# A change to a kernel

A Trainium2 kernel in Tile for eight cores. Each change is traced through the code before it is run; then its result is given, and at the end why.

## The inputs

From the reference program:

~~~python
D_MODEL = 1024
BATCH = 1
SEQ = 1024
DEPTH = 1
CHUNK = 64
N_MEM = 256
MEM_HEADS = 4
MEM_HEAD_DIM = D_MODEL // MEM_HEADS
MIX_WIDTH = D_MODEL
HG_WIDTH = MIX_WIDTH // 2
HG_HEADS = 4
HG_HEAD_DIM = HG_WIDTH // HG_HEADS
SB_WIDTH = MIX_WIDTH - HG_WIDTH
SB_HEADS = 8
SB_HEAD_DIM = SB_WIDTH // SB_HEADS
SB_BLOCK = 128
D_FF = 2816
IN_COLS = 4 * HG_WIDTH + 3 * SB_WIDTH
EPS = 1e-6
kernel_name = "hybrid_hgrn2_stickbreaking_macaron_layer"
_drawn_inputs = setup_float32
def setup_float32(seed: int = 0) -> dict:
    key = jax.random.key(0)
    ks = jax.random.split(key, 24)
    f32 = jnp.float32
    def w(k, shape, fan_in, gain=1.0):
        return (jax.random.normal(k, shape, f32) * (gain * fan_in ** -0.5)).astype(f32)
    def norm_gain(k, shape):
        return (1.0 + 0.02 * jax.random.normal(k, shape, f32)).astype(f32)
    return {
        "x": jax.random.normal(ks[0], (BATCH, SEQ, D_MODEL), f32),
        "mem": jax.random.normal(ks[1], (BATCH, N_MEM, D_MODEL), f32),
        "ffn1_norm": norm_gain(ks[2], (DEPTH, D_MODEL)),
        "ffn1_w_gu": w(ks[3], (DEPTH, D_MODEL, 2 * D_FF), D_MODEL),
        "ffn1_w_down": w(ks[4], (DEPTH, D_FF, D_MODEL), D_FF),
        "mix_norm": norm_gain(ks[5], (DEPTH, D_MODEL)),
        "w_in": w(ks[6], (DEPTH, D_MODEL, IN_COLS), D_MODEL),
        "hg_lb_raw": (0.5 * jax.random.normal(ks[7], (DEPTH + 1, HG_WIDTH), f32)).astype(f32),
        "hg_gnorm": norm_gain(ks[8], (DEPTH, HG_WIDTH)),
        "sb_gnorm": norm_gain(ks[9], (DEPTH, SB_WIDTH)),
        "w_out": w(ks[10], (DEPTH, MIX_WIDTH, D_MODEL), MIX_WIDTH),
        "mem_q_norm": norm_gain(ks[11], (DEPTH, D_MODEL)),
        "mem_kv_norm": norm_gain(ks[12], (DEPTH, D_MODEL)),
        "mem_w_q": w(ks[13], (DEPTH, D_MODEL, D_MODEL), D_MODEL),
        "mem_w_kv": w(ks[14], (DEPTH, D_MODEL, 2 * D_MODEL), D_MODEL),
        "mem_w_o": w(ks[15], (DEPTH, D_MODEL, D_MODEL), D_MODEL),
        "ffn2_norm": norm_gain(ks[16], (DEPTH, D_MODEL)),
        "ffn2_w_gu": w(ks[17], (DEPTH, D_MODEL, 2 * D_FF), D_MODEL),
        "ffn2_w_down": w(ks[18], (DEPTH, D_FF, D_MODEL), D_FF),
        "final_norm": norm_gain(ks[19], (D_MODEL,)),
    }
def setup_float32(seed=0):
    import zlib
    import numpy as np
    out = dict(_drawn_inputs(seed))
    spreads = {}
    factors = {'ffn1_norm': 5.357,
     'mix_norm': 2.816,
     'hg_gnorm': 8.0,
     'sb_gnorm': 14.311,
     'mem_q_norm': 8.0,
     'mem_kv_norm': 8.0,
     'ffn2_norm': 8.0,
     'final_norm': 8.052}
    for name, (base, spread) in spreads.items():
        noise = np.random.default_rng([zlib.crc32(name.encode()), seed]).standard_normal(out[name].shape)
        drawn = base * np.exp(spread * noise) if base else spread * noise
        out[name] = __import__('jax').numpy.asarray(drawn.astype(out[name].dtype))
    for name, factor in factors.items():
        out[name] = (out[name] * factor).astype(out[name].dtype)
    return out
def setup_inputs():
    return {k: jnp.asarray(v).astype(jnp.bfloat16) for k, v in setup_float32(0).items()}
~~~

## The kernel

This version passes the check below. Parts that the changes do not touch are left out, as marked.

~~~python
from concourse import mybir
import concourse.bass as bass
from concourse.masks import make_identity
BF = mybir.dt.bfloat16
F32 = mybir.dt.float32
H = mybir.dt.float16
A = mybir.ActivationFunctionType
ALU = mybir.AluOpType
AX = mybir.AxisListType
ET = mybir.EngineType
ALL = [list(range(8))]
EPS = 1e-6
RC = 63488
R2 = RC + 15872
R3 = R2 + 49152
E0 = 33792
# ... lines 17 to 19 left out
def kernel(tc, ins, outs):
    nc = tc.nc
    with (
        tc.sbuf_pool(name="P", bufs=1) as P,
        tc.sbuf_pool(name="R", bufs=1) as R,
# ... lines 25 to 31 stand in the diff
    V, S, G, T = nc.vector, nc.scalar, nc.gpsimd, nc.tensor
    pid = nc.sync.partition_id()
    flight = []
    def rt(shape, dt, off, name):
        return R.tile(shape, dt, name=name, offset=off)
    def mm():
        return PSM.tile([128, 512], F32, name="mm")
    def acc():
        return PSA.tile([128, 512], F32, name="acc")
    def trp(dt=H):
        return PST.tile([128, 8, 128], dt, name="tr")
    def load(o, i):
        ins_ = nc.sync.dma_start(out=o, in_=i)
        if len(flight) >= IN_FLIGHT:
            tc.add_manual_dep(ins_.ins, flight[-IN_FLIGHT].ins.name,
# ... lines 47 to 50 left out
    def copy(eng, o, i):
        if eng is S:
            S.activation(o, i, A.Copy)
        else:
            eng.tensor_copy(o, i)
    def bc(ap, n):
        return ap.unsqueeze(2).to_broadcast([ap.shape[0], ap.shape[1], n])
    def mid_bc(ap, n, m):
        return ap.unsqueeze(1).to_broadcast([ap.shape[0], n, m])
    def bcast(cc, dst, src, sem, kind="rearrange", pattern="R p S f -> S p R f"):
        cc.remote_dma_broadcast_einops(dst[:], src[:], remote_sem=sem, **{kind: pattern})
    r1 = rt([128, 8, 256], H, RC, "r1")
    r2 = rt([128, 8, 96], H, RC + 4096, "r2")
    qT = rt([64, 8, 128], H, RC + 5632, "qT")
    kT = rt([64, 8, 128], H, RC + 7680, "kT")
    vr = rt([128, 8, 64], H, RC + 9728, "vr")
    fr = rt([128, 8, 128], H, RC + 10752, "fr")
    qr = rt([128, 8, 128], H, RC + 12800, "qr")
    ir = rt([128, 8, 64], H, RC + 14848, "ir")
# ... lines 70 to 76 stand in the diff
    wg1h = wg1[:].bitcast(H)
    wgv = ins["ffn1_w_gu"][0].rearrange("(k p) (two c) -> p k two c", p=128, two=2)
# ... lines 79 to 84 stand in the diff
            load(wg1[:, ks, 256 * two:256 * two + 256], wgv[:, ks, two, bass.ds(pid * 256, 256)])
    for t in range(1, 8):
        load(xs[t][:], x3[t])
    for two in range(2):
# ... lines 89 to 94 stand in the diff
    V.tensor_copy(ident_h[:], ident[:])
    onesf = P.tile([128, 128], F32, name="onesf")
    V.memset(onesf[:], 1.0)
# ... lines 98 to 101 left out
    def pow_rstd(dst):
        V.tensor_scalar(dst, dst, 1.0 / 1024, EPS, op0=ALU.mult, op1=ALU.add)
        G.tensor_tensor(dst, dst, mhalf[:, 0:dst.shape[1]], op=ALU.pow)
    vps = trp(BF)
    T.transpose(vps[:, 0, 0:8], vrow[0:8, :], ident[0:8, 0:8])
# ... lines 107 to 123 stand in the diff
            xt = rt([128, 8, 128], BF, 16384 + 2048 * t, f"xT{t}")
            ps = trp(BF)
            for k in range(8):
                T.transpose(ps[:, k, :], xs[t][:, k * 128:(k + 1) * 128], ident[:])
            copy(V, xt[:], ps[:])
            xT.append(xt)
        def gate_up(t, a, c0, w):
            ps = mm()
            for k in range(8):
                T.matmul(ps[:, 0:2 * w], xT[t][:, k, :], wg1h[:, k, c0:c0 + 2 * w], start=(k == 0), stop=(k == 7))
            so = (t % 2) * 256
            S.activation(sil[:, so:so + w], ps[:, 0:w], A.Silu, scale=ss1[:, t:t + 1])
# ... lines 136 to 180 stand in the diff
        mT = rt([128, 8, 256], H, 53760, "mT")
        wd1 = []
        wdv = ins["ffn1_w_down"][0].rearrange("(n two p) c -> n p two c", p=128, two=2)
        for n in range(11):
            w = rt([128, 2, 1024], BF, R2 + 4096 * n, f"wd1_{n}")
# ... lines 186 to 188 left out
            if n == 1:
# ... lines 190 to 192 left out
                wkvv = ins["mem_w_kv"][0].rearrange("(k p) (two c) -> p k two c", p=128, two=2)
                for two in range(2):
                    load(wkv[:, :, two, :], wkvv[:, :, two, bass.ds(pid * 128, 128)])
            if n == 8:
                xown = P.tile([128, 1024], BF, name="xr0")
# ... lines 198 to 220 stand in the diff
            T.matmul(ps[:, 0:256], wkv[:, k, 0, :], mT[:, k, :], start=(k == 0), stop=(k == 7))
        S.activation(kvs[:, 0:256], ps[:, 0:256], A.Copy)
        for n in range(2):
            ps = mm()
# ... lines 225 to 230 stand in the diff
        r2f = r2[:].rearrange("p r f -> p (r f)")
        def transposes(dst, src, c0, n, eng):
            ps = trp()
# ... lines 234 to 256 stand in the diff
                pow_rstd(dst)
# ... lines 258 to 304 stand in the diff
                V.tensor_tensor(d4[:, :, hh, :], psv[p0], mid_bc(rbf[p0], 4, 128), op=ALU.mult)
        def proj_N(n, dst):
            ps = mm()
# ... lines 308 to 318 stand in the diff
        V.tensor_tensor(lbw[:, 0:1], vt[:, 44:45], vt[:, 45:46], op=ALU.subtract)
        V.tensor_scalar(lbw[:, 1:2], lbw[:, 0:1], 40.0, -40.0, op0=ALU.min, op1=ALU.max)
        e = rt([128, 1024], F32, 18432, "e")
        L1 = rt([128, 1024], F32, 22528, "L1")
        L2 = rt([128, 1024], F32, 26624, "L2")
        B = rt([128, 1024], F32, 30720, "B")
        S.activation(lbw[:, 2:3], lbw[:, 1:2], A.Exp)
        S.activation(lbw[:, 3:4], lbw[:, 2:3], A.Ln, bias=1.0)
        V.tensor_tensor(lbw[:, 4:5], lbw[:, 1:2], lbw[:, 3:4], op=ALU.subtract)
        S.activation(lbw[:, 5:6], lbw[:, 4:5], A.Exp)
        frf = fr[:].rearrange("p r t -> p (r t)")
        qrf = qr[:].rearrange("p r t -> p (r t)")
        V.tensor_scalar(frf, frf, -1.0, 44.0, op0=ALU.mult, op1=ALU.min)
# ... lines 332 to 373 stand in the diff
        load(ghg[:], ins["hg_gnorm"][0].partition_broadcast(128))
        wout = rt([128, 8, 1024], BF, R2, "wout")
        wmq = rt([128, 8, 1024], BF, R2 + 16384, "wmq")
        wmo = rt([128, 8, 1024], BF, R2 + 32768, "wmo")
        for w, n in ((wout, "w_out"), (wmq, "mem_w_q"), (wmo, "mem_w_o")):
# ... lines 379 to 383 left out
        def load_wg2(b):
            w = rt([128, 2, 8, 352], BF, R3 + 11264 * b if b < 5 else 11264 * (b - 5), f"wg2_{b}")
            for two in range(2):
                for kh in range(2):
                    load(w[:, two, 4 * kh:4 * kh + 4, :], wg2v[:, 4 * kh:4 * kh + 4, two, b, :])
# ... lines 389 to 395 stand in the diff
        off.append(off[-1])
        sp = rt([128, 4608], H, 0, "sp")
        sw = rt([128, 4608], H, 9216, "sw")
        qTn = rt([64, 1024], H, 32768, "qTn")
        qTf = qT[:].rearrange("p r t -> p (r t)")
        S.preload_act_table_set("softplus")
        pieces = []
# ... lines 403 to 409 left out
        for j, c, w in pieces:
            ps = mm()
            o = off[j] + c
            T.matmul(ps[:, 0:w], kT[:, j, :], qTf[:, j * 128 + c:j * 128 + c + w], start=True, stop=(c > 0),
                     skip_group_check=True)
            if c == 0:
                T.matmul(ps[:, 0:128], ident[:], mneg[:], start=False, stop=True, skip_group_check=True)
            S.activation(sp[:, o:o + w], ps[:, 0:w], A.Softplus, scale=0.125)
            lo = max(c, 128)
            if lo < c + w:
                V.tensor_tensor(sp[:, off[j] + lo:o + w], sp[:, off[j] + lo:o + w],
# ... lines 421 to 455 stand in the diff
            for cc_ in range(4):
                c = 4 * g + cc_
                for i in range(4):
                    n = 32 * (i + 1)
                    T.matmul(psv[0:n, cc_, 32 * i:32 * i + 32],
# ... lines 461 to 478 stand in the diff
                     skip_group_check=True)
            if c == 0:
                T.matmul(ps[:, 0:128], ident[:], mpos[:], start=False, stop=False, skip_group_check=True)
            lo = max(c, 128)
            if lo < c + w:
                T.matmul(ps[:, lo - c:w], mstr[:], sp[:, off[j + 1] + lo - 128:off[j + 1] + c + w - 128],
# ... lines 485 to 497 stand in the diff
    for b in range(5, 8):
# ... lines 499 to 512 stand in the diff
    hst = P.tile([128, 12], F32, name="hst")
    def head_norm(src, nh, hd, c0, dst):
        f = src[:].rearrange("p r v -> p (r v)")
        V.tensor_tensor(sqh[:], f, f, op=ALU.mult)
        st = hst[:, c0:c0 + nh]
        V.tensor_reduce(st, sqh[:].rearrange("p (h d) -> p h d", h=nh), AX.X, ALU.add)
        S.activation(st, st, A.Ln, scale=1.0 / hd, bias=epst[:])
# ... lines 520 to 562 stand in the diff
            for dc in range(2):
                r_ = (2 * g + hh) * 2 + dc
                T.matmul(psv[:, hh, :], q2T[:, r_, :], kva[:, r_, 0:256], start=(dc == 0), stop=(dc == 1))
        mx = mst[:, 2 * g:2 * g + 2]
        V.tensor_reduce(mx, psv, AX.X, ALU.max)
        V.tensor_scalar(mx, mx, rs3[:], -1.0, op0=ALU.mult, op1=ALU.mult)
        for hh in range(2):
# ... lines 570 to 585 stand in the diff
            r_ = 4 * g + r4
            for n in range(2):
# ... lines 588 to 639 stand in the diff
~~~

## The check

Each version is built for the chip and then run in the instruction-level simulator with its race detector on. The run must end, and the outputs must be finite and agree with the reference within bounds. A version can fail by a data race, a semaphore race, a deadlock, NaN or inf, wrong values, a read of memory that it has not written, or a refusal by the build. The simulator fills memory that was never written with NaN and refuses most reads of bytes that still belong to an earlier tile. Tile gives a tile its slot at its first write; tiles of one tag take their slots in the order in which the code first writes them, while other ready work may be reordered; a deadlock over slots is found when the kernel is built.

## Change 1, to the kernel above

~~~diff
--- before.py
+++ after.py
@@ -25,7 +25,7 @@
         tc.psum_pool(name="PSA", bufs=2) as PSA,
         tc.psum_pool(name="PSM", bufs=4) as PSM,
         tc.psum_pool(name="PST", bufs=2) as PST,
-        tc.manual_schedule(engines={ET.Pool, ET.SP, ET.Activation}),
+        tc.manual_schedule(engines={ET.Pool, ET.SP, ET.Activation, ET.DVE, ET.PE}),
     ):
         body(tc, nc, ins, outs[0], P, R, PSA, PSM, PST)
 def body(tc, nc, ins, out, P, R, PSA, PSM, PST):
@@ -70,7 +70,6 @@
     kva = P.tile([128, 8, 512], H, name="kva")
     osr = P.tile([128, 8, 64], H, name="osr")
     ohr = P.tile([128, 8, 64], H, name="ohr")
-    S.preload_act_table_set("silu_and_others")
     x3 = ins["x"][0].rearrange("(t p) c -> t p c", p=128)
     xs = [rt([128, 1024], BF, 2048 * t, f"x{t}") for t in range(8)]
     wg1 = rt([128, 8, 704], BF, 32768, "wg1")
@@ -79,6 +78,11 @@
     vrow = P.tile([46, 128], BF, name="vrow")
     load(xs[0][:], x3[0])
     S.dma_start(out=vrow[0:8, :], in_=ins["ffn1_norm"][0].rearrange("(k p) -> k p", p=128))
+    S.preload_act_table_set("silu_and_others")
+    for i, n in enumerate(("mix_norm", "mem_q_norm", "mem_kv_norm", "ffn2_norm")):
+        S.dma_start(out=vrow[8 * i + 8:8 * i + 16, :], in_=ins[n][0].rearrange("(k p) -> k p", p=128))
+    S.dma_start(out=vrow[40:44, :], in_=ins["sb_gnorm"][0].rearrange("(k p) -> k p", p=128))
+    S.dma_start(out=vrow[44:46, :], in_=ins["hg_lb_raw"][:, :])
     for kh in range(2):
         ks = slice(4 * kh, 4 * kh + 4)
         for two in range(2):
@@ -89,6 +93,13 @@
         load(wg1[:, :, 512 + 96 * two:608 + 96 * two], wgv[:, :, two, bass.ds(pid * 96 + 2048, 96)])
     zer = P.tile([128, 128], BF, name="zer")
     V.memset(zer[:], 0.0)
+    warm = P.tile([128, 512], BF, name="hT")
+    V.memset(warm[:], 0.0)
+    def keep_warm(n):
+        ps = acc()
+        for _ in range(n):
+            T.matmul(ps[:], zer[:], warm[:], start=True, stop=True)
+    keep_warm(10)
     ident = P.tile([128, 128], BF, name="ident")
     make_identity(nc, ident[:])
     ident_h = P.tile([128, 128], H, name="ident_h")
@@ -107,17 +118,15 @@
     vt0 = P.tile([128, 8], F32, name="vt0")
     V.tensor_copy(vt0[:], vps[:, 0, 0:8])
     cc1 = tc.collective(replica_groups=ALL,
-                        shared_outs=[t[:] for t in (r1, r2, kva, fr, qT, kT, vr, qr, ir, ohr, osr)], sems=8)
+                        shared_outs=[t[:] for t in (r1, r2, kva, fr, qT, kT, vr, qr, ir, ohr, osr)], sems=9)
     with cc1 as cc:
-        s_r1, s_r2, s_kv, s_f, s_sb, s_qi, s_oh, s_os = cc.sems
+        s_r1, s_r2, s_kv, s_f, s_sb, s_q, s_iv, s_oh, s_os = cc.sems
         ss1 = P.tile([128, 8], F32, name="ss1")
         sqj = P.tile([128, 1024], BF, name="sqj")
         a1 = rt([128, 8, 256], H, 44032, "a1")
         a2 = rt([128, 8, 96], H, 48128, "a2")
         sil = P.tile([128, 512], H, name="sil")
         xT = []
-        for k in range(8):
-            V.tensor_scalar(wg1h[:, k, 0:512], wg1[:, k, 0:512], vt0[:, k:k + 1], None, op0=ALU.mult)
         def prep(t):
             S.activation(sqj[:], xs[t][:], A.Square, accum_out=ss1[:, t:t + 1])
             pow_rstd(ss1[:, t:t + 1])
@@ -136,45 +145,11 @@
             V.scalar_tensor_tensor(a[:, t, :], ps[:, w:2 * w], ss1[:, t:t + 1], sil[:, so:so + w],
                                    op0=ALU.mult, op1=ALU.mult)
         prep(0)
+        for k in range(4):
+            V.tensor_scalar(wg1h[:, k, 0:512], wg1[:, k, 0:512], vt0[:, k:k + 1], None, op0=ALU.mult)
         prep(1)
-        for t in range(8):
-            if t + 2 < 8:
-                prep(t + 2)
-            gate_up(t, a1, 0, 256)
-        bcast(cc, r1, a1, s_r1)
-        for i, n in enumerate(("mix_norm", "mem_q_norm", "mem_kv_norm", "ffn2_norm")):
-            S.dma_start(out=vrow[8 * i + 8:8 * i + 16, :], in_=ins[n][0].rearrange("(k p) -> k p", p=128))
-        S.dma_start(out=vrow[40:44, :], in_=ins["sb_gnorm"][0].rearrange("(k p) -> k p", p=128))
-        S.dma_start(out=vrow[44:46, :], in_=ins["hg_lb_raw"][:, :])
-        for k in range(8):
-            V.tensor_scalar(wg1h[:, k, 512:704], wg1[:, k, 512:704], vt0[:, k:k + 1], None, op0=ALU.mult)
-        for t in range(8):
-            gate_up(t, a2, 512, 96)
-        bcast(cc, r2, a2, s_r2)
-        trii = P.tile([128, 128], H, name="trii")
-        G.memset(trii[:], 1.0)
-        G.affine_select(out=trii[:], in_=trii[:], compare_op=ALU.is_ge, fill=0.0, base=0,
-                        pattern=[[-1, 128]], channel_multiplier=1)
-        mstr = P.tile([128, 128], H, name="mstr")
-        G.memset(mstr[:], 1.0)
-        G.affine_select(out=mstr[:], in_=mstr[:], compare_op=ALU.is_gt, fill=0.0, base=0,
-                        pattern=[[1, 128]], channel_multiplier=-1)
-        mincl = P.tile([128, 128], H, name="mincl")
-        G.memset(mincl[:], 1.0)
-        G.affine_select(out=mincl[:], in_=mincl[:], compare_op=ALU.is_ge, fill=0.0, base=0,
-                        pattern=[[1, 128]], channel_multiplier=-1)
-        mneg = P.tile([128, 128], BF, name="mneg")
-        G.memset(mneg[:], 0.0)
-        G.affine_select(out=mneg[:], in_=mneg[:], compare_op=ALU.is_gt, fill=-1e6, base=0,
-                        pattern=[[1, 128]], channel_multiplier=-1)
-        mpos = P.tile([128, 128], BF, name="mpos")
-        G.memset(mpos[:], 0.0)
-        G.affine_select(out=mpos[:], in_=mpos[:], compare_op=ALU.is_gt, fill=1e6, base=0,
-                        pattern=[[1, 128]], channel_multiplier=-1)
-        vps = trp(BF)
-        T.transpose(vps[:, 0, 0:46], vrow[:, :], ident[0:46, 0:46])
-        vt = P.tile([128, 46], F32, name="vt")
-        V.tensor_copy(vt[:], vps[:, 0, 0:46])
+        for k in range(4, 8):
+            V.tensor_scalar(wg1h[:, k, 0:512], wg1[:, k, 0:512], vt0[:, k:k + 1], None, op0=ALU.mult)
         wkv = rt([128, 8, 2, 128], BF, R3 + 49152, "wkv")
         mem = rt([128, 2, 1024], BF, 49664, "mem")
         memh = mem[:].bitcast(H)
@@ -198,23 +173,60 @@
                 load(xown[:], ins["x"][0][bass.ds(pid * 128, 128), :])
         winv = ins["w_in"][0].rearrange("(k p) c -> p k c", p=128)
         wg_in = {}
-        for i, (n, c0) in enumerate((("f", 512), ("sq", 2048), ("sk", 2560), ("sv", 3072), ("q", 0), ("i", 1024), ("g", 1536))):
+        for i, (n, c0) in enumerate((("f", 512), ("sq", 2048), ("sk", 2560), ("q", 0), ("i", 1024), ("sv", 3072), ("g", 1536))):
             w = rt([128, 8, 512], BF, R3 + 8192 * i, f"win_{n}")
             for half in range(4):
                 ks = slice(2 * half, 2 * half + 2)
                 load(w[:, ks, :], winv[:, ks, c0:c0 + 512])
             wg_in[n] = w
         ssm = P.tile([128, 2], F32, name="ssm")
-        for t in range(2):
-            S.activation(sqj[:], mem[:, t, :], A.Square, accum_out=ssm[:, t:t + 1])
-        S.preload_act_table_set("natural_log_exp_and_others")
-        pow_rstd(ssm[:])
-        for t in range(2):
+        for t in range(8):
+            if t + 2 < 8:
+                prep(t + 2)
+            gate_up(t, a1, 0, 256)
+            if t == 4:
+                trii = P.tile([128, 128], H, name="trii")
+                G.memset(trii[:], 1.0)
+                G.affine_select(out=trii[:], in_=trii[:], compare_op=ALU.is_ge, fill=0.0, base=0,
+                                pattern=[[-1, 128]], channel_multiplier=1)
+                mstr = P.tile([128, 128], H, name="mstr")
+                G.memset(mstr[:], 1.0)
+                G.affine_select(out=mstr[:], in_=mstr[:], compare_op=ALU.is_gt, fill=0.0, base=0,
+                                pattern=[[1, 128]], channel_multiplier=-1)
+                mincl = P.tile([128, 128], H, name="mincl")
+                G.memset(mincl[:], 1.0)
+                G.affine_select(out=mincl[:], in_=mincl[:], compare_op=ALU.is_ge, fill=0.0, base=0,
+                                pattern=[[1, 128]], channel_multiplier=-1)
+                mneg = P.tile([128, 128], BF, name="mneg")
+                G.memset(mneg[:], 0.0)
+                G.affine_select(out=mneg[:], in_=mneg[:], compare_op=ALU.is_gt, fill=-1e6, base=0,
+                                pattern=[[1, 128]], channel_multiplier=-1)
+                mpos = P.tile([128, 128], BF, name="mpos")
+                G.memset(mpos[:], 0.0)
+                G.affine_select(out=mpos[:], in_=mpos[:], compare_op=ALU.is_gt, fill=1e6, base=0,
+                                pattern=[[1, 128]], channel_multiplier=-1)
+                vps = trp(BF)
+                T.transpose(vps[:, 0, 0:46], vrow[:, :], ident[0:46, 0:46])
+                vt = P.tile([128, 46], F32, name="vt")
+                V.tensor_copy(vt[:], vps[:, 0, 0:46])
+            if t == 5:
+                for k in range(8):
+                    V.tensor_scalar(wg1h[:, k, 512:704], wg1[:, k, 512:704], vt0[:, k:k + 1], None, op0=ALU.mult)
+            if t == 6:
+                for m in range(2):
+                    S.activation(sqj[:], mem[:, m, :], A.Square, accum_out=ssm[:, m:m + 1])
+                pow_rstd(ssm[:])
+        bcast(cc, r1, a1, s_r1)
+        def mem_T(t):
             V.tensor_scalar(memh[:, t, :], mem[:, t, :], ssm[:, t:t + 1], None, op0=ALU.mult)
             ps = trp()
             for k in range(8):
                 T.transpose(ps[:, k, :], memh[:, t, k * 128:(k + 1) * 128], ident_h[:])
             V.tensor_tensor(mT[:, :, t * 128:(t + 1) * 128], ps[:], bc(vt[:, 24:32], 128), op=ALU.mult)
+        for t in range(3):
+            gate_up(t, a2, 512, 96)
+            if t < 2:
+                mem_T(t)
         kvs = P.tile([128, 512], H, name="kvs")
         ps = mm()
         for k in range(8):
@@ -225,6 +237,10 @@
             for k in range(8):
                 T.matmul(ps[:, 0:128], mT[:, k, n * 128:(n + 1) * 128], wkv[:, k, 1, :], start=(k == 0), stop=(k == 7))
             S.activation(kvs[:, 256 + n * 128:384 + n * 128], ps[:, 0:128], A.Copy)
+        for t in range(3, 8):
+            gate_up(t, a2, 512, 96)
+        S.preload_act_table_set("natural_log_exp_and_others")
+        bcast(cc, r2, a2, s_r2)
         bcast(cc, kva, kvs, s_kv, "repeat", "R p f -> S p R f")
         aT = rt([128, 22, 128], H, 57856, "aT")
         r1f = r1[:].rearrange("p r f -> p (r f)")
@@ -234,23 +250,25 @@
             for c in range(n):
                 T.transpose(ps[:, c, :], src[:, c * 128:(c + 1) * 128], ident_h[:])
             copy(eng, dst[:, c0:c0 + n, :], ps[:, 0:n, :])
+        y0, y1 = acc(), acc()
+        def down(y, h, lo, hi):
+            for c in range(lo, hi):
+                T.matmul(y[:], aT[:, c, :], wd1[c // 2][:, c % 2, h * 512:(h + 1) * 512],
+                         start=(c == 0), stop=(c == 21))
         cc.wait_inc(s_r1, 16, acquire=[r1[:]])
         transposes(aT, r1f[:, 0:1024], 0, 8, V)
         transposes(aT, r1f[:, 1024:2048], 8, 8, S)
+        for h, y in ((0, y0), (1, y1)):
+            down(y, h, 0, 16)
         cc.wait_inc(s_r2, 16, acquire=[r2[:]])
         transposes(aT, r2f[:, :], 16, 6, V)
-        y0, y1 = acc(), acc()
-        for lo, hi in ((0, 16), (16, 22)):
-            for h, y in ((0, y0), (1, y1)):
-                for c in range(lo, hi):
-                    T.matmul(y[:], aT[:, c, :], wd1[c // 2][:, c % 2, h * 512:(h + 1) * 512],
-                             start=(c == 0), stop=(c == 21))
+        for h, y in ((0, y0), (1, y1)):
+            down(y, h, 16, 22)
         ssr = P.tile([128, 16], F32, name="ssr")
-        def finish_residual(y0, y1, scale, xin, xout, col):
-            for h, y in ((0, y0), (1, y1)):
-                sl = slice(h * 512, (h + 1) * 512)
-                V.scalar_tensor_tensor(xout[:, sl], y[:], scale, xin[:, sl], op0=ALU.mult, op1=ALU.add)
-                S.activation(sqj[:, sl], xout[:, sl], A.Square, accum_out=ssr[:, col + h:col + h + 1])
+        def residual(h, y, scale, xin, xout, col):
+            sl = slice(h * 512, (h + 1) * 512)
+            V.scalar_tensor_tensor(xout[:, sl], y[:], scale, xin[:, sl], op0=ALU.mult, op1=ALU.add)
+            S.activation(sqj[:, sl], xout[:, sl], A.Square, accum_out=ssr[:, col + h:col + h + 1])
         def rstd_of(dst, col, pool):
             V.tensor_tensor(dst, ssr[:, col:col + 1], ssr[:, col + 1:col + 2], op=ALU.add)
             if pool:
@@ -258,47 +276,46 @@
             else:
                 S.activation(dst, dst, A.Ln, scale=1.0 / 1024, bias=epst[:])
                 S.activation(dst, dst, A.Exp, scale=-0.5)
-        def normT(xb, g0):
+        def residual_T(y0, y1, scale, xin, xout, col, g0):
             hT = P.tile([128, 8, 128], H, name="hT")
-            for h in range(2):
+            for h, y in ((0, y0), (1, y1)):
+                residual(h, y, scale, xin, xout, col)
                 ps = trp()
                 for c in range(4):
-                    T.transpose(ps[:, c, :], xb[:, (4 * h + c) * 128:(4 * h + c + 1) * 128], ident_h[:])
+                    T.transpose(ps[:, c, :], xout[:, (4 * h + c) * 128:(4 * h + c + 1) * 128], ident_h[:])
                 V.tensor_tensor(hT[:, 4 * h:4 * h + 4, :], ps[:, 0:4, :],
                                 bc(vt[:, g0 + 4 * h:g0 + 4 * h + 4], 128), op=ALU.mult)
             return hT
+        def col_proj(w, c0, hT, after=None):
+            ps = mm()
+            psv = ps[:].rearrange("p (h t) -> p h t", h=4)
+            for c in range(4):
+                for k in range(4):
+                    T.matmul(psv[:, c, :], w[:, k, c0 + c * 128:c0 + (c + 1) * 128], hT[:, k, :],
+                             start=(c == 0 and k == 0), stop=False, skip_group_check=True)
+            for c in range(4):
+                for k in range(4, 8):
+                    T.matmul(psv[:, c, :], w[:, k, c0 + c * 128:c0 + (c + 1) * 128], hT[:, k, :],
+                             start=False, stop=(k == 7), skip_group_check=True)
+            return psv
         x1 = P.tile([128, 1024], H, name="xr1")
-        finish_residual(y0, y1, 0.5, xown, x1, 0)
-        h2T = normT(x1, 8)
+        h2T = residual_T(y0, y1, 0.5, xown, x1, 0, 8)
         rs2 = P.tile([128, 1], F32, name="rs2")
         rstd_of(rs2[:], 0, True)
         dg = P.tile([128, 128], F32, name="dg")
         V.tensor_scalar(dg[:], ident[:], rs2[:], None, op0=ALU.mult)
-        rbp = mm()
-        T.matmul(rbp[:, 0:128], onesf[:], dg[:], start=True, stop=True)
         rbf = P.tile([128, 128], F32, name="rbf")
-        S.activation(rbf[:], rbp[:, 0:128], A.Copy)
         sqs = rt([64, 8, 128], H, 34816, "sqs")
         sks = rt([64, 8, 128], H, 36864, "sks")
         vs = rt([128, 8, 64], H, 38912, "vs")
         fs = rt([128, 8, 128], H, 39936, "fs")
         qs = rt([128, 8, 128], H, 41984, "qs")
         is_ = rt([128, 8, 64], H, 44032, "is")
-        def proj_T(n):
-            ps = mm()
-            psv = ps[:].rearrange("p (h t) -> p h t", h=4)
-            for c in range(4):
-                for k in range(8):
-                    T.matmul(psv[:, c, :], wg_in[n][:, k, c * 128:(c + 1) * 128], h2T[:, k, :],
-                             start=(k == 0), stop=(k == 7))
-            return psv
-        def proj_hg(n, dst):
-            psv = proj_T(n)
+        def proj_hg(psv, dst):
             for d in range(2):
                 V.tensor_tensor(dst[:].rearrange("p (h d) t -> p h d t", d=2)[:, :, d, :], psv,
                                 mid_bc(rbf[:], 4, 128), op=ALU.mult)
-        def proj_sb(n, dst):
-            psv = proj_T(n)
+        def proj_sb(psv, dst):
             d4 = dst[:].rearrange("d (c h) t -> d c h t", h=2)
             for hh in range(2):
                 p0 = slice(64 * hh, 64 * hh + 64)
@@ -308,11 +325,15 @@
             for k in range(8):
                 T.matmul(ps[:], h2T[:, k, :], wg_in[n][:, k, :], start=(k == 0), stop=(k == 7))
             S.activation(dst, ps[:], A.Copy, scale=rs2[:])
-        proj_hg("f", fs)
+        pf = col_proj(wg_in["f"], 0, h2T)
+        rbp = mm()
+        T.matmul(rbp[:, 0:128], onesf[:], dg[:], start=True, stop=True)
+        S.activation(rbf[:], rbp[:, 0:128], A.Copy)
+        proj_hg(pf, fs)
         bcast(cc, fr, fs, s_f)
-        proj_sb("sq", sqs)
+        proj_sb(col_proj(wg_in["sq"], 0, h2T), sqs)
         bcast(cc, qT, sqs, s_sb)
-        proj_sb("sk", sks)
+        proj_sb(col_proj(wg_in["sk"], 0, h2T), sks)
         bcast(cc, kT, sks, s_sb)
         cc.wait_inc(s_f, 16, acquire=[fr[:]])
         lbw = P.tile([128, 8], F32, name="lbw")
@@ -332,42 +353,14 @@
         S.activation(e[:], frf, A.Exp)
         S.activation(L1[:], e[:], A.Ln, bias=1.0)
         S.activation(L2[:], e[:], A.Ln, scale=lbw[:, 5:6], bias=1.0)
+        Lk = rt([128, 1024], F32, 53248, "Lk")
+        V.scalar_tensor_tensor(Lk[:], frf, lbw[:, 3:4], L1[:], op0=ALU.subtract, op1=ALU.subtract)
+        proj_hg(col_proj(wg_in["q"], 0, h2T), qs)
+        bcast(cc, qr, qs, s_q)
+        proj_N("i", is_[:].rearrange("p s f -> p (s f)"))
+        bcast(cc, ir, is_, s_iv)
         proj_N("sv", vs[:].rearrange("p s f -> p (s f)"))
-        bcast(cc, vr, vs, s_sb)
-        proj_hg("q", qs)
-        bcast(cc, qr, qs, s_qi)
-        proj_N("i", is_[:].rearrange("p s f -> p (s f)"))
-        bcast(cc, ir, is_, s_qi)
-        V.tensor_tensor_scan(B[:], L2[:], L1[:], 0.0, op0=ALU.add, op1=ALU.subtract)
-        V.scalar_tensor_tensor(L1[:], frf, lbw[:, 3:4], L1[:], op0=ALU.subtract, op1=ALU.subtract)
-        Bs = B[:].rearrange("p (n t) -> p n t", t=32)
-        B4 = B[:].rearrange("p (c i t) -> p c i t", c=8, i=4)
-        mids = B4[:, :, :, 15]
-        D = rt([128, 1024], F32, 26624, "D")
-        Eq = rt([128, 1024], BF, 45056, "Eq")
-        Kb = rt([128, 8, 4, 32], BF, 47104, "Kb")
-        Qm = rt([128, 1024], BF, 49152, "Qm")
-        Qi = rt([128, 8, 4, 32], BF, 51200, "Qi")
-        V.tensor_tensor(D[:].rearrange("p (n t) -> p n t", t=32), Bs, Bs[:, :, 15:16].to_broadcast([128, 32, 32]),
-                        op=ALU.subtract)
-        S.activation(Eq[:], D[:], A.Exp)
-        ww = P.tile([128, 8, 4, 4], F32, name="ww")
-        wwh = P.tile([128, 8, 4, 4], BF, name="wwh")
-        fsc = P.tile([128, 7, 4], F32, name="fsc")
-        fsh = P.tile([128, 7, 4], BF, name="fsh")
-        dcy = P.tile([128, 8], F32, name="dcy")
-        V.tensor_tensor(ww[:], mids.unsqueeze(3).to_broadcast([128, 8, 4, 4]),
-                        mids.unsqueeze(2).to_broadcast([128, 8, 4, 4]), op=ALU.subtract)
-        V.tensor_scalar(ww[:], ww[:], 0.0, None, op0=ALU.min)
-        S.activation(wwh[:], ww[:], A.Exp)
-        V.tensor_tensor(fsc[:], B4[:, 1:8, :, 15], B4[:, 0:7, 3, 15:16].to_broadcast([128, 7, 4]), op=ALU.subtract)
-        S.activation(fsh[:], fsc[:], A.Exp)
-        V.memset(dcy[:, 0:1], 0.0)
-        S.activation(dcy[:, 1:8], fsc[:, :, 3], A.Exp)
-        V.tensor_tensor(L1[:], L1[:], D[:], op=ALU.subtract)
-        S.activation(Kb[:].rearrange("p c i t -> p (c i t)"), L1[:], A.Exp)
-        dcb = rt([128, 64, 8], F32, 20480, "dcb")
-        G.tensor_copy(dcb[:], mid_bc(dcy[:], 64, 8))
+        bcast(cc, vr, vs, s_iv)
         gx = rt([128, 512], H, 57856, "gx")
         proj_N("g", gx[:])
         ghg = rt([128, 512], BF, 58880, "ghg")
@@ -389,7 +382,29 @@
             wg2.append(w)
         for b in range(5):
             load_wg2(b)
-        cc.wait_inc(s_sb, 48, acquire=[qT[:], kT[:], vr[:]])
+        V.tensor_tensor_scan(B[:], L2[:], L1[:], 0.0, op0=ALU.add, op1=ALU.subtract)
+        Bs = B[:].rearrange("p (n t) -> p n t", t=32)
+        B4 = B[:].rearrange("p (c i t) -> p c i t", c=8, i=4)
+        mids = B4[:, :, :, 15]
+        D = rt([128, 1024], F32, 26624, "D")
+        Eq = rt([128, 1024], BF, 45056, "Eq")
+        Kb = rt([128, 8, 4, 32], BF, 47104, "Kb")
+        Qm = rt([128, 1024], BF, 49152, "Qm")
+        Qi = rt([128, 8, 4, 32], BF, 51200, "Qi")
+        V.tensor_tensor(D[:].rearrange("p (n t) -> p n t", t=32), Bs, Bs[:, :, 15:16].to_broadcast([128, 32, 32]),
+                        op=ALU.subtract)
+        V.tensor_tensor(Lk[:], Lk[:], D[:], op=ALU.subtract)
+        ww = P.tile([128, 8, 4, 4], F32, name="ww")
+        wwh = P.tile([128, 8, 4, 4], BF, name="wwh")
+        fsc = P.tile([128, 7, 4], F32, name="fsc")
+        fsh = P.tile([128, 7, 4], BF, name="fsh")
+        dcy = P.tile([128, 8], F32, name="dcy")
+        V.tensor_tensor(ww[:], mids.unsqueeze(3).to_broadcast([128, 8, 4, 4]),
+                        mids.unsqueeze(2).to_broadcast([128, 8, 4, 4]), op=ALU.subtract)
+        V.tensor_scalar(ww[:], ww[:], 0.0, None, op0=ALU.min)
+        V.tensor_tensor(fsc[:], B4[:, 1:8, :, 15], B4[:, 0:7, 3, 15:16].to_broadcast([128, 7, 4]), op=ALU.subtract)
+        V.memset(dcy[:, 0:1], 0.0)
+        cc.wait_inc(s_sb, 32, acquire=[qT[:], kT[:]])
         off = [0]
         for j in range(8):
             off.append(off[-1] + (8 - j) * 128)
@@ -421,35 +436,46 @@
                                 sp[:, off[j + 1] + lo - 128:off[j + 1] + c + w - 128], op=ALU.add)
         V.tensor_scalar(qTn[:], qTf, -0.125, None, op0=ALU.mult)
         S.preload_act_table_set("natural_log_exp_and_others")
-        cc.wait_inc(s_qi, 32, acquire=[qr[:], ir[:]])
-        V.tensor_tensor(Qm[:], qrf, Eq[:], op=ALU.mult)
+        S.activation(wwh[:], ww[:], A.Exp)
+        S.activation(Kb[:].rearrange("p c i t -> p (c i t)"), Lk[:], A.Exp)
+        S.activation(Eq[:], D[:], A.Exp)
+        S.activation(fsh[:], fsc[:], A.Exp)
+        S.activation(dcy[:, 1:8], fsc[:, :, 3], A.Exp)
         Qm4 = Qm[:].rearrange("p (c i t) -> p c i t", c=8, i=4)
-        Ki = [None]
-        ko = 53248
-        for i in (3, 1, 2):
+        Ki = [Kb, None, None, None]
+        for i, ko, eng in ((3, 53248, V), (1, 55296, G), (2, 56320, G)):
             ki = rt([128, 8, i + 1, 32], BF, ko, f"ki{i}")
-            ko += 512 * (i + 1)
-            V.tensor_tensor(ki[:], Kb[:, :, 0:i + 1, :], wwh[:, :, i, 0:i + 1].unsqueeze(3).to_broadcast([128, 8, i + 1, 32]),
-                            op=ALU.mult)
-            Ki.append(ki)
-        Ki = [Kb, Ki[2], Ki[3], Ki[1]]
+            eng.tensor_tensor(ki[:], Kb[:, :, 0:i + 1, :],
+                              wwh[:, :, i, 0:i + 1].unsqueeze(3).to_broadcast([128, 8, i + 1, 32]), op=ALU.mult)
+            Ki[i] = ki
+        dcb = rt([128, 64, 8], F32, 20480, "dcb")
+        G.tensor_copy(dcb[:], mid_bc(dcy[:], 64, 8))
         KdN = rt([128, 8, 128], BF, 18432, "KdN")
-        ps = trp(BF)
-        for c in range(8):
-            T.transpose(ps[:, c, :], Ki[3][:, c, :, :].rearrange("p i t -> p (i t)"), ident[:])
-        V.tensor_copy(KdN[:], ps[:])
-        V.tensor_tensor(Qi[:, 1:8, :, :].rearrange("p c i t -> p (c i) t"),
-                        Qm4[:, 1:8, :, :].rearrange("p c i t -> p (c i) t"),
-                        bc(fsh[:].rearrange("p c i -> p (c i)"), 32), op=ALU.mult)
-        kvp = mm()
-        kvp3 = kvp[:].rearrange("p (v c) -> p v c", c=8)
-        for c in range(8):
-            T.matmul(kvp3[:, :, c], KdN[:, c, :], ir[:, c, :], start=True, stop=True, skip_group_check=True)
         Sal = rt([128, 64, 8], BF, 22528, "Sal")
-        V.tensor_tensor_scan(Sal[:].rearrange("p v c -> p (v c)"), dcb[:].rearrange("p v c -> p (v c)"),
-                             kvp[:], 0.0, op0=ALU.mult, op1=ALU.add)
         At = rt([128, 8, 128], H, 23552, "At")
-        for g in range(2):
+        oss = rt([128, 8, 64], H, 30720, "oss")
+        ohs = rt([128, 8, 64], H, 31744, "ohs")
+        op_ = acc()
+        opv = op_[:].rearrange("p (c v) -> p c v", c=8)
+        def hg_state():
+            ps = trp(BF)
+            for c in range(8):
+                T.transpose(ps[:, c, :], Ki[3][:, c, :, :].rearrange("p i t -> p (i t)"), ident[:])
+            cc.wait_inc(s_q, 16, acquire=[qr[:]])
+            V.tensor_tensor(Qm[:], qrf, Eq[:], op=ALU.mult)
+            V.tensor_copy(KdN[:], ps[:])
+            V.tensor_tensor(Qi[:, 1:8, :, :].rearrange("p c i t -> p (c i) t"),
+                            Qm4[:, 1:8, :, :].rearrange("p c i t -> p (c i) t"),
+                            bc(fsh[:].rearrange("p c i -> p (c i)"), 32), op=ALU.mult)
+        def hg_kv():
+            cc.wait_inc(s_iv, 32, acquire=[ir[:], vr[:]])
+            kvp = mm()
+            kvp3 = kvp[:].rearrange("p (v c) -> p v c", c=8)
+            for c in range(8):
+                T.matmul(kvp3[:, :, c], KdN[:, c, :], ir[:, c, :], start=True, stop=True, skip_group_check=True)
+            V.tensor_tensor_scan(Sal[:].rearrange("p v c -> p (v c)"), dcb[:].rearrange("p v c -> p (v c)"),
+                                 kvp[:], 0.0, op0=ALU.mult, op1=ALU.add)
+        def hg_att(g):
             ps = mm()
             psv = ps[:].rearrange("p (c t) -> p c t", c=4)
             T.matmul(ps[:], zer[:], Qm[:, 0:512], start=True, stop=False, skip_group_check=True)
@@ -461,18 +487,16 @@
                              Ki[i][:, c, 0:i + 1, :].rearrange("p i t -> p (i t)"), Qm4[:, c, i, :],
                              start=False, stop=(cc_ == 3 and i == 3), skip_group_check=True)
             V.tensor_tensor(At[:, 4 * g:4 * g + 4, :], psv, mid_bc(mincl[:], 4, 128), op=ALU.mult)
-        op_ = acc()
-        opv = op_[:].rearrange("p (c v) -> p c v", c=8)
-        for c in range(8):
-            T.matmul(opv[:, c, :], At[:, c, :], ir[:, c, :], start=True, stop=(c == 0))
-            if c:
-                T.matmul(opv[:, c, :], Qi[:, c, :, :].rearrange("p i t -> p (i t)"), Sal[:, :, c - 1],
-                         start=False, stop=True)
-        oss = rt([128, 8, 64], H, 30720, "oss")
-        ohs = rt([128, 8, 64], H, 31744, "ohs")
-        V.tensor_copy(ohs[:].rearrange("p c v -> p (c v)"), op_[:])
-        bcast(cc, ohr, ohs, s_oh)
-        for j, c, w in pieces:
+        def hg_out():
+            for c in range(8):
+                T.matmul(opv[:, c, :], At[:, c, :], ir[:, c, :], start=True, stop=(c == 0))
+                if c:
+                    T.matmul(opv[:, c, :], Qi[:, c, :, :].rearrange("p i t -> p (i t)"), Sal[:, :, c - 1],
+                             start=False, stop=True)
+            V.tensor_copy(ohs[:].rearrange("p c v -> p (c v)"), op_[:])
+            bcast(cc, ohr, ohs, s_oh)
+        ops = acc()
+        def sb_weights(j, c, w):
             ps = mm()
             o = off[j] + c
             T.matmul(ps[:, 0:w], kT[:, j, :], qTn[:, j * 128 + c:j * 128 + c + w], start=True, stop=False,
@@ -485,13 +509,28 @@
                          start=False, stop=False, skip_group_check=True)
             T.matmul(ps[:, 0:w], trii[:], sp[:, o:o + w], start=False, stop=True, skip_group_check=True)
             S.activation(sw[:, o:o + w], ps[:, 0:w], A.Exp, scale=-1.0)
-        ops = acc()
-        for i in range(8):
-            for j in range(i + 1):
+        def sb_values(j):
+            for i in range(j, 8):
                 o = off[j] + (i - j) * 128
-                T.matmul(ops[:, i * 64:(i + 1) * 64], sw[:, o:o + 128], vr[:, j, :], start=(j == 0), stop=(j == i))
+                T.matmul(ops[:, i * 64:(i + 1) * 64], sw[:, o:o + 128], vr[:, j, :], start=(j == 7), stop=(j == 0),
+                         skip_group_check=True)
+        hg_steps = {3: hg_state, 5: hg_kv, 6: lambda: hg_att(0), 7: lambda: hg_att(1), 9: hg_out}
+        for n, (j, c, w) in enumerate(pieces):
+            sb_weights(j, c, w)
+            if n in hg_steps:
+                hg_steps[n]()
+        for j in reversed(range(8)):
+            sb_values(j)
         V.tensor_copy(oss[:].rearrange("p c v -> p (c v)"), ops[:])
         bcast(cc, osr, oss, s_os)
+        ge = rt([128, 512], F32, 59904, "ge")
+        gs = rt([128, 512], H, 61952, "gs")
+        V.tensor_scalar(ge[:], gx[:], -1.0, 44.0, op0=ALU.mult, op1=ALU.min)
+        S.activation(ge[:], ge[:], A.Exp)
+        S.activation(ge[:], ge[:], A.Ln, bias=1.0)
+        S.activation(gs[:], ge[:], A.Exp, scale=-1.0)
+        V.tensor_tensor(gx[:], gx[:], ghg[:], op=ALU.mult)
+        V.tensor_tensor(gx[:], gx[:], gs[:], op=ALU.mult)
         cc.wait_inc(s_kv, 16, acquire=[kva[:]])
         cc.wait_inc(s_oh, 16, acquire=[ohr[:]])
         cc.wait_inc(s_os, 16, acquire=[osr[:]])
@@ -499,14 +538,6 @@
         load_wg2(b)
     wd2 = []
     wdv2 = ins["ffn2_w_down"][0].rearrange("(n two p) c -> n p two c", p=128, two=2)
-    ge = rt([128, 512], F32, 59904, "ge")
-    V.tensor_scalar(ge[:], gx[:], -1.0, 44.0, op0=ALU.mult, op1=ALU.min)
-    S.activation(ge[:], ge[:], A.Exp)
-    S.activation(ge[:], ge[:], A.Ln, bias=1.0)
-    gs = rt([128, 512], H, 61952, "gs")
-    S.activation(gs[:], ge[:], A.Exp, scale=-1.0)
-    V.tensor_tensor(gx[:], gx[:], ghg[:], op=ALU.mult)
-    V.tensor_tensor(gx[:], gx[:], gs[:], op=ALU.mult)
     sqh = rt([128, 512], BF, E0 + 0, "sqh")
     on = rt([128, 1024], H, E0 + 2048, "on")
     oT = rt([128, 8, 128], H, E0 + 4096, "oT")
@@ -520,43 +551,36 @@
         S.activation(st, st, A.Exp, scale=-0.5)
         V.tensor_tensor(dst.rearrange("p (h d) -> p h d", h=nh), f.rearrange("p (h d) -> p h d", h=nh),
                         bc(st, hd), op=ALU.mult)
+    y0, y1 = acc(), acc()
+    def w_out(lo, hi):
+        for h, y in ((0, y0), (1, y1)):
+            for c in range(lo, hi):
+                T.matmul(y[:], oT[:, c, :], wout[:, c, h * 512:(h + 1) * 512], start=(c == 0), stop=(c == 7))
     head_norm(ohr, 4, 128, 8, on[:, 0:512])
     V.tensor_tensor(on[:, 0:512], on[:, 0:512], gx[:], op=ALU.mult)
     ps = trp()
     for c in range(4):
         T.transpose(ps[:, c, :], on[:, c * 128:(c + 1) * 128], ident_h[:])
     V.tensor_copy(oT[:, 0:4, :], ps[:, 0:4, :])
+    w_out(0, 4)
     head_norm(osr, 8, 64, 0, on[:, 512:1024])
     ps = trp()
     for c in range(4):
         T.transpose(ps[:, c, :], on[:, 512 + c * 128:640 + c * 128], ident_h[:])
     V.tensor_tensor(oT[:, 4:8, :], ps[:, 0:4, :], bc(vt[:, 40:44], 128), op=ALU.mult)
-    y0 = acc()
-    y1 = acc()
-    order = [0, 1, 2, 3, 4, 5, 6, 7]
-    for lo in (0, 4):
-        for h, y in ((0, y0), (1, y1)):
-            for n in range(lo, lo + 4):
-                c = order[n]
-                T.matmul(y[:], oT[:, c, :], wout[:, c, h * 512:(h + 1) * 512], start=(n == 0), stop=(n == 7))
+    w_out(4, 8)
     x2 = P.tile([128, 1024], H, name="xr0")
-    finish_residual(y0, y1, 1.0, x1, x2, 2)
-    h3T = normT(x2, 16)
+    h3T = residual_T(y0, y1, 1.0, x1, x2, 2, 16)
     rs3 = P.tile([128, 1], F32, name="rs3")
     rstd_of(rs3[:], 2, False)
     V.tensor_scalar(rs3[:], rs3[:], 0.0625, None, op0=ALU.mult)
     q2T = rt([128, 8, 128], H, E0 + 6144, "q2T")
-    for g in range(2):
-        ps = mm()
-        psv = ps[:].rearrange("p (h t) -> p h t", h=4)
-        for c in range(4):
-            for k in range(8):
-                T.matmul(psv[:, c, :], wmq[:, k, (4 * g + c) * 128:(4 * g + c + 1) * 128], h3T[:, k, :],
-                         start=(k == 0), stop=(k == 7))
-        copy(S if g else V, q2T[:, 4 * g:4 * g + 4, :], psv)
     pr = rt([128, 4, 256], H, E0 + 8192, "pr")
     mst = P.tile([128, 12], F32, name="mst")
-    for g in range(2):
+    pT = rt([128, 8, 128], H, E0 + 10240, "pT")
+    o2T = rt([128, 8, 128], H, E0 + 12288, "o2T")
+    dgh = P.tile([128, 4, 128], H, name="sil")
+    def scores(g):
         ps = mm()
         psv = ps[:].rearrange("p (h n) -> p h n", h=2)
         for hh in range(2):
@@ -570,16 +594,19 @@
             h = 2 * g + hh
             S.activation(pr[:, h, :], psv[:, hh, :], A.Exp, scale=rs3[:], bias=mst[:, h:h + 1],
                          accum_out=mst[:, 4 + h:5 + h])
-    V.reciprocal(mst[:, 8:12], mst[:, 4:8])
-    V.tensor_tensor(pr[:], pr[:], bc(mst[:, 8:12], 256), op=ALU.mult)
-    pT = rt([128, 8, 128], H, E0 + 10240, "pT")
-    ps = trp()
-    for h in range(4):
-        for n in range(2):
-            T.transpose(ps[:, 2 * h + n, :], pr[:, h, n * 128:(n + 1) * 128], ident_h[:])
-    copy(V, pT[:], ps[:])
-    o2T = rt([128, 8, 128], H, E0 + 12288, "o2T")
-    for g in range(2):
+    def probs_T(g):
+        V.reciprocal(mst[:, 8 + 2 * g:10 + 2 * g], mst[:, 4 + 2 * g:6 + 2 * g])
+        for hh in range(2):
+            h = 2 * g + hh
+            V.tensor_scalar(dgh[:, h, :], ident_h[:], mst[:, 8 + h:9 + h], None, op0=ALU.mult)
+        ps = mm()
+        psv = ps[:].rearrange("p (r t) -> p r t", r=4)
+        for hh in range(2):
+            h = 2 * g + hh
+            for n in range(2):
+                T.matmul(psv[:, 2 * hh + n, :], pr[:, h, n * 128:(n + 1) * 128], dgh[:, h, :], start=True, stop=True)
+        copy(S if g else V, pT[:, 4 * g:4 * g + 4, :], psv)
+    def values(g):
         ps = mm()
         psv = ps[:].rearrange("p (r t) -> p r t", r=4)
         for r4 in range(4):
@@ -588,52 +615,85 @@
                 T.matmul(psv[:, r4, :], kva[:, r_, 256 + n * 128:384 + n * 128], pT[:, (r_ // 2) * 2 + n, :],
                          start=(n == 0), stop=(n == 1))
         copy(S if g else V, o2T[:, 4 * g:4 * g + 4, :], psv)
-    y0 = acc()
-    y1 = acc()
-    for h, y in ((0, y0), (1, y1)):
-        for c in range(8):
-            T.matmul(y[:], o2T[:, c, :], wmo[:, c, h * 512:(h + 1) * 512], start=(c == 0), stop=(c == 7))
+    copy(V, q2T[:, 0:4, :], col_proj(wmq, 0, h3T))
+    psv = col_proj(wmq, 512, h3T)
+    scores(0)
+    copy(S, q2T[:, 4:8, :], psv)
+    scores(1)
+    probs_T(0)
+    values(0)
+    probs_T(1)
+    values(1)
+    y0, y1 = acc(), acc()
+    for lo, hi in ((0, 4), (4, 8)):
+        for h, y in ((0, y0), (1, y1)):
+            for c in range(lo, hi):
+                T.matmul(y[:], o2T[:, c, :], wmo[:, c, h * 512:(h + 1) * 512], start=(c == 0), stop=(c == 7))
     for n in range(11):
         w = rt([128, 2, 1024], BF, R2 + 4096 * n, f"wd2_{n}")
         for two in range(2):
             load(w[:, two, :], wdv2[n][:, two, :])
         wd2.append(w)
     x3_ = P.tile([128, 1024], H, name="xr1")
-    finish_residual(y0, y1, 1.0, x2, x3_, 4)
-    h4T = normT(x3_, 32)
+    h4T = residual_T(y0, y1, 1.0, x2, x3_, 4, 32)
+    S.preload_act_table_set("silu_and_others")
     rs4 = P.tile([128, 1], F32, name="rs4")
     rstd_of(rs4[:], 4, True)
-    S.preload_act_table_set("silu_and_others")
     gfin = rt([128, 1024], BF, E0 + 27648, "gfin")
     S.dma_start(out=gfin[:], in_=ins["final_norm"][:].partition_broadcast(128))
     af = rt([128, 2816], H, E0 + 14336, "af")
+    sil = P.tile([128, 512], H, name="sil")
     aT2 = rt([128, 22, 128], H, E0 + 19968, "aT2")
+    done = 0
     for b in range(8):
         pg = mm()
         pu = mm()
         for two, p_ in ((0, pg), (1, pu)):
             for k in range(8):
                 T.matmul(p_[:, 0:352], h4T[:, k, :], wg2[b][:, two, k, :], start=(k == 0), stop=(k == 7))
+        ready = 352 * b // 128
+        if ready > done:
+            transposes(aT2, af[:, done * 128:ready * 128], done, ready - done, V)
+            done = ready
         sl = sil[:, 0:352]
         S.activation(sl, pg[:, 0:352], A.Silu, scale=rs4[:])
         V.scalar_tensor_tensor(af[:, b * 352:(b + 1) * 352], pu[:, 0:352], rs4[:], sl,
                                op0=ALU.mult, op1=ALU.mult)
-    yall = rt([128, 8, 1024], BF, R3, "yall")
-    with tc.collective(replica_groups=ALL, shared_outs=[yall[:]], sems=1) as cc:
-        for c0, n, eng in ((0, 4, V), (4, 4, S), (8, 4, V), (12, 4, S), (16, 3, V), (19, 3, S)):
-            transposes(aT2, af[:, c0 * 128:(c0 + n) * 128], c0, n, eng)
-        y0 = acc()
-        y1 = acc()
-        for h, y in ((0, y0), (1, y1)):
-            for c in range(22):
-                T.matmul(y[:], aT2[:, c, :], wd2[c // 2][:, c % 2, h * 512:(h + 1) * 512],
-                         start=(c == 0), stop=(c == 21))
-        x4 = rt([128, 1024], F32, E0 + 0, "x4")
-        finish_residual(y0, y1, 0.5, x3_, x4, 6)
-        rs5 = P.tile([128, 1], F32, name="rs5")
+    y0, y1 = acc(), acc()
+    def down2(y, h, lo, hi):
+        for c in range(lo, hi):
+            T.matmul(y[:], aT2[:, c, :], wd2[c // 2][:, c % 2, h * 512:(h + 1) * 512],
+                     start=(c == 0), stop=(c == 21))
+    x4 = rt([128, 1024], F32, E0 + 0, "x4")
+    u0 = rt([128, 512], H, E0 + 4096, "u0")
+    u1 = rt([128, 514], BF, E0 + 5120, "u1")
+    ya0 = rt([128, 8, 512], H, R3, "ya0")
+    ya1 = rt([128, 8, 514], BF, R3 + 8192, "ya1")
+    yn = rt([128, 8, 512], BF, R3 + 16416, "yn")
+    rs5 = P.tile([128, 1], F32, name="rs5")
+    with tc.collective(replica_groups=ALL, shared_outs=[ya0[:], ya1[:]], sems=2) as cc:
+        s_y0, s_y1 = cc.sems
+        down2(y0, 0, 0, 19)
+        transposes(aT2, af[:, 19 * 128:22 * 128], 19, 3, V)
+        down2(y0, 0, 19, 22)
+        residual(0, y0, 0.5, x3_, x4, 6)
+        V.tensor_tensor(u0[:], x4[:, 0:512], gfin[:, 0:512], op=ALU.mult)
+        bcast(cc, ya0, u0, s_y0, "repeat", "R p f -> S p R f")
+        down2(y1, 1, 0, 22)
+        residual(1, y1, 0.5, x3_, x4, 6)
         rstd_of(rs5[:], 6, True)
-        yb = rt([128, 1024], BF, E0 + 25600, "yb")
-        V.scalar_tensor_tensor(yb[:], x4[:], rs5[:], gfin[:], op0=ALU.mult, op1=ALU.mult)
-        bcast(cc, yall, yb, cc.sems[0], "repeat", "R p f -> S p R f")
-        cc.wait_inc(cc.sems[0], 16, acquire=[yall[:]])
-    nc.sync.dma_start(out=out[0].rearrange("(r p) c -> p r c", p=128), in_=yall[:])
+        V.scalar_tensor_tensor(u1[:, 0:512], x4[:, 512:1024], rs5[:], gfin[:, 512:1024], op0=ALU.mult, op1=ALU.mult)
+        V.tensor_copy(u1[:, 512:513], rs5[:])
+        V.tensor_tensor(u1[:, 513:514], rs5[:], u1[:, 512:513], op=ALU.subtract)
+        bcast(cc, ya1, u1, s_y1, "repeat", "R p f -> S p R f")
+        cc.wait_inc(s_y0, 16, acquire=[ya0[:]])
+        cc.wait_inc(s_y1, 16, acquire=[ya1[:]])
+    ov = out[0].rearrange("(r p) c -> p r c", p=128)
+    for q in range(2):
+        nc.sync.dma_start(out=ov[:, 4 * q:4 * q + 4, 512:1024], in_=ya1[:, 4 * q:4 * q + 4, 0:512])
+    rsr = P.tile([128, 8], F32, name="rsr")
+    V.tensor_tensor(rsr[:], ya1[:, :, 512], ya1[:, :, 513], op=ALU.add)
+    for r in range(8):
+        V.tensor_scalar(yn[:, r, :], ya0[:, r, :], rsr[:, r:r + 1], None, op0=ALU.mult)
+        if r % 4 == 3:
+            nc.sync.dma_start(out=ov[:, r - 3:r + 1, 0:512], in_=yn[:, r - 3:r + 1, :])
~~~

### Trace

1. Hunks in order.
- `manual_schedule` gains `ET.DVE, ET.PE`, so all five engines run in written order.
- The silu preload and the remaining `vrow` DMAs move earlier on the Scalar queue.
- `warm` takes tag `hT`; `keep_warm` uses one `acc` bank.
- The collective has 9 semaphores; `s_qi` becomes `s_q` and `s_iv`.
- Gate/up moves after the `wd1`/`win` loads; the masks, `vt` and the memory norm move inside its loop, and `mem_T` plus the `kvs` matmuls go between `a2` trips.
- `win` order becomes f, sq, sk, q, i, sv, g.
- `residual_T` and `col_proj` replace `normT` and `proj_T`.
- `Lk` is a new buffer at 53248. The exps go after the softplus phase; the HG steps go into the piece loop; `sb_values` runs j downwards.
- `ge`/`gs` move into the collective.
- `probs_T` transposes by a diagonal; `dgh` takes tag `sil`.
- The tail transposes `af` early and sends `u0` and `u1` separately into `ya0` and `ya1`.

2. Does in-order PE/DVE cause a slot cycle at the start? `wkv` is at R3+49152 with 4096 bytes. `win_g` (i=6) starts at the same R3+49152. Its load is written before the `wkv` matmuls, so SP waits there until they finish. Those matmuls need `mT`, which needs `mem` and `vt`. `mem` and `wkv` are loaded at `n == 1`, ahead of `win_g`; `vrow` comes on the Scalar queue. Nothing they need sits behind `win_g` on SP, so there is no cycle.

3. First trips of gate/up. `prep(0)`, `wg1h` k=0..3, `prep(1)`, k=4..7, then t=0: `prep(2)`, `gate_up(0)`. Each `gate_up(t)` has `xT[t]`. At t=5 columns 512:704 are scaled, while t=6 and 7 read columns 0:512 only. At t=7 no prep remains. The `a2` trips follow the scaling. `vt` is made at t=4, after all `vrow` DMAs are written, and is first read in `mem_T`. `ssm` is made at t=6, before `mem_T(0)`. Ordered.

4. Addresses of the early loads: `a1` 44032..48128, `a2` ..49664, `mem` 49664..53760, `mT` 53760..57856, `aT` 57856..63488. They abut and do not overlap, so loading `mem` earlier hits nothing.

5. Activation tables: the two `mem` squares and both `kvs` copies now run under silu, which already serves Square in `prep`; Copy is among the cheap functions that the Trainium skill's ScalarE page puts in every set. The log/exp preload precedes `Ln`. Later Exps follow the second log/exp preload; `ge` uses Exp and Ln under it.

6. `acc` has two banks. `warm` matmuls finish, then `y0`, `y1`; then `op_` is first written at n=9 and `ops` after the piece loop. `w_out` takes both after `V.tensor_copy(ohs...)` and `V.tensor_copy(oss...)`. No third live tile.

7. `col_proj`: only c=0,k=0 has `start`. Does c=1,k=0 add to stale data? The Trainium skill's PSUM page says `first_mm` clears the bits of the whole bank over the written quadrants, and a later matmul overwrites where the bit is clear. Output is 128 partitions, so c=1..3 overwrite first, then k=4..7 adds. Nothing else starts a group in that bank in between. Correct.

8. `sb_values`: j=7 has only i=7, with `start`. j=6 writes i=6 (bit clear, overwrite) and i=7 (adds). At j=0, all eight columns get their last term. By the same rule each i collects j=0..i. Correct.

9. HG buffers. `Lk` 53248..57344 lies over the released tail of `mem` and over `mT`. `ki3` 53248..55296, `ki1` ..56320 and `ki2` 56320..57856 overlie `Lk`, but each reads `Kb`, which is the last use of `Lk`. `qTn` at 32768 overlies `B` (30720..34816); the last reads of `B` are `ww` and `fsc`, written earlier on DVE. `D` at 26624 takes over `L2` after the scan. `KdN` and `dcb` take `e`; `Sal` and `At` take `L1`, last read by the scan. All operands of the two `G.tensor_tensor` are SBUF, legal for GpSimd.

10. Semaphores: `s_sb` receives `qT` and `kT`, wait 32; `s_q` receives `qr`, wait 16; `s_iv` receives `ir` and `vr`, wait 32. Nine names unpack nine. Can a wait block its own sender? All five sends are written before the first of these three waits, so peers on the same code reach them. `ir` is first read in `hg_kv` after the wait, and `vr` in `sb_values` later still. Every wait takes the full sum, so no partial count is relied on.

11. Piece loop. Widths 128 to 1024 fill `sp` to 4608 columns. The list itself is left out, but rows of at most 512 columns cannot make fewer than 12 pieces, so n=9 exists. PE n=3: transposes into `tr`; DVE waits `s_q`, makes `Qm`, copies `KdN`; n=5 uses `KdN`; n=6,7 use `Qm`; n=9 uses `At`, `Sal`, `Qi`. Each `mm` bank is drained by ScalarE or DVE with no dependence on a later PE instruction. No cycle.

12. `probs_T`: out[n,t] = sum over k of `pr[k,n]*dgh[k,t]`, which is pr[t,n]/sum[t]. Index 4g+2hh+n equals 2h+n, as `values` reads with `(r_ // 2) * 2 + n`. The sum is at least about 1 after the max shift, so fp16 reciprocals are finite. `dgh` waits for gate/up's `sil`; the final `sil` waits for `dgh`. `scores(0)` uses `q2T[:, 0:4]`, already copied; 4:8 are copied before `scores(1)`. Live `mm` tiles stay within four.

13. Tail `ready`: 0,2,5,8,11,13,16,19. At b=7 columns up to 2432 are needed and 2464 are written. The last transposes cover 19..22 after `af` block 7. `down2(y0, 0, 0, 19)` reads only finished chunks.

14. Tail space: `u0` E0+4096..5120, `u1` 1028 bytes to E0+6148. That overruns `q2T`'s start by 4 bytes: is it live? `q2T` was last read in `scores`, and `u1` depends on the much later residual, so it is dead. `ya0` R3..+8192, `ya1` ..+16416, `yn` ..+24608; these cover dead `wg2` tiles, and `shared_outs` declares the remote targets.

15. Values: out low half is `x4*gfin` in fp16 times rstd; a gain near 8 leaves ample fp16 range. `u1[:,512]` is rounded rstd and 513 its remainder, summed into F32 `rsr`. `ya0` and `ya1` are both acquired before reading. The four output DMAs cover 512:1024 and 0:512 for all r, disjointly.

16. Whether the builder accepts a 514-column broadcast is not settled by any printed line; the Trainium skill does not say it is barred. The riskiest new access is the interleaved read of `ir`/`vr`, closed by `cc.wait_inc(s_iv, 32, acquire=[ir[:], vr[:]])`. No fault was found; the forecast is a pass.

Verdict before the run: it passes the check (chance of passing: 80 in 100).

### Result

The version passed the check.

## Why change 1 passed

A near version deadlocked:

~~~text
concourse.bass_interp.DeadlockException: Deadlock detected!
Tile sil_1405 (needed by I-1493, InstTensorScalarPtr from kernel.py::601) is waiting for a slot of tag 'sil' (without tag= or offset=, a tile's tag is its name) of pool 'P' (bufs=1); all of that tag's slots are held by sil_195.
Tile wd2_8_1572 (needed by I-1573, InstDMACopy from kernel.py::44) is waiting for a slot of tag 'offset=112128 bytes=4096 bufs=1 align_bytes=32' of pool 'R' (bufs=1); live tiles on the bytes of that tag's free slots: wmo_973.
If the tiles on a line above must be live at the same time, raise bufs= for their tag or give some of them another tag.
[cut]
~~~

From that version to this one (the hunks that bear on the fault; 4 others are left out):

~~~diff
--- before.py
+++ after.py
@@ -643,4 +643,5 @@
     S.dma_start(out=gfin[:], in_=ins["final_norm"][:].partition_broadcast(128))
     af = rt([128, 2816], H, E0 + 14336, "af")
+    sil = P.tile([128, 512], H, name="sil")
     aT2 = rt([128, 22, 128], H, E0 + 19968, "aT2")
     done = 0
~~~

The place most easily broken is tag `sil` in pool `P`, which has `bufs=1`. The first `sil` tile serves `gate_up`. The change adds `dgh = P.tile([128, 4, 128], H, name="sil")`, so `dgh` can take the slot only after the last use of that first tile.

The final loop also writes through the Python name: `sl = sil[:, 0:352]`. The added `sil = P.tile([128, 512], H, name="sil")` rebinds it to a third tile. The first is therefore finished after the last `gate_up`, `dgh` after `probs_T(1)`, and only then is the third written.

Without that line the final loop kept using the first tile. Its last use then needed `h4T`, hence `x3_`, `o2T`, `pT` and `dgh`, while `dgh` waited for its slot: a cycle. The message says so: `sil_1405` waits for the slot, held by `sil_195`. I-1493, an InstTensorScalarPtr from line 601, is the `V.tensor_scalar(dgh[:, h, :]...` write: by the hunk numbers that write stands on line 601, and the near version's line numbers agree with this version's up to the added line.

The second line follows from the first. `wd2_8` starts at R2+32768, 112128, where `wmo` lies, and the last reads of `wmo` need `o2T`.

The message gives the one slot of the tag (`bufs=1`) and the tile that holds it; Tile frees a slot only after every access to the tile that holds it. Tile found this while building, so the version was never run.

On a chip. No chip run of this version is shown, and a pass in the simulator leaves that open.

The trace in hindsight. The forecast was right. Step 12 decided it: "`dgh` waits for gate/up's `sil`; the final `sil` waits for `dgh`". That order is right, but the step did not quote the line that makes the final `sil` a new tile, and step 16 named `ir`/`vr` as the riskiest access instead.

Two steps slip in details that change nothing. Step 1 says that the silu preload moves earlier on the Scalar queue, but it moves later, behind the first `vrow` DMA; only the remaining `vrow` DMAs move earlier. Step 5 speaks of both `kvs` copies, but there are three, one of 256 columns and two of 128, and the two `mem` squares already ran under silu before the change. Step 11 rested on the left-out list of pieces and assumed rows cut at 512 columns; four rows of two and four of one do make 12. The pass settles the doubt of step 16: the builder accepted the 514-column broadcast.

To carry over. When a change puts a new tile under the tag of a `bufs=1` tile, look for every later use of the old Python name. If one depends on the new tile, for example bind it to a fresh tile, raise `bufs=` for the tag or give the new tile another tag; left as it is, the slot is never freed.
